# A change to a kernel

A Trainium2 kernel in raw Bass. Each change is traced through the code before it is run; then its result is given, and at the end why.

## The inputs

From the reference program:

~~~python
D_MODEL = 1024
BATCH = 1
SEQ = 512
DEPTH = 2
GRID_W = 64
CTX_LEN = 256
FOUR_GROUPS = 4
FOUR_GC = D_MODEL // 8
FOUR_WIDTH = FOUR_GROUPS * FOUR_GC
NA_HEADS = 8
NA_HEAD_DIM = D_MODEL // 16
NA_WIDTH = NA_HEADS * NA_HEAD_DIM
NA_WIN_ROWS = 8
NA_WIN_COLS = 16
POOL_SIZES = (2, 4, 8, 16)
POOL_GC = D_MODEL // len(POOL_SIZES)
MLP_HIDDEN = 4 * D_MODEL
N_MOD = 6
RMS_EPS = 1e-6
N_EVEN = (DEPTH + 1) // 2
N_ODD = DEPTH // 2
DEPTH_2 = 1
MEM_LEN = 256
HEAD_DIM = 64
NSA_HEADS = D_MODEL // 128
NSA_KV_HEADS = NSA_HEADS // 4
NSA_GROUP = NSA_HEADS // NSA_KV_HEADS
NSA_WIDTH = NSA_HEADS * HEAD_DIM
NSA_KV_WIDTH = NSA_KV_HEADS * HEAD_DIM
CMP_BLOCK = 32
CMP_STRIDE = 16
CMP_HIDDEN = 2 * HEAD_DIM
SLC_BLOCK = 64
N_SELECT = 8
WINDOW = 256
NSA_QBLOCK = SLC_BLOCK
GLA_HEADS = 4
GLA_DK = 64
GLA_DV = 128
GLA_KEY_WIDTH = GLA_HEADS * GLA_DK
GLA_VAL_WIDTH = GLA_HEADS * GLA_DV
GLA_GATE_RANK = 16
GLA_TAU = 16.0
GLA_CHUNK = 64
XATTN_HEADS = 4
XATTN_HEAD_DIM = 128
def setup_inputs(seed=0):
    out = dict(first_inputs(seed))
    for name, value in second_inputs(seed + 1).items():
        if name != "x":
            out[name + "_2"] = value
    return out
def setup_inputs(seed=0):
    import zlib
    import numpy as np
    out = dict(_drawn_inputs(seed))
    spreads = {}
    factors = {'norm1_g': 5.687,
     'q_norm_g': 8.0,
     'k_norm_g': 8.0,
     'rpb': 8.0,
     'ln_mix_g_2': 7.952,
     'nsa_gate_b_2': 8.0,
     'cmp_pos_k_2': 8.0,
     'cmp_w1_k_2': 6.755,
     'cmp_w2_k_2': 6.883,
     'cmp_pos_v_2': 7.015,
     'gla_b_alpha_2': 4.514,
     'gla_norm_g_2': 8.0,
     'ln_x_g_2': 8.0,
     'ln_mem_g_2': 8.0,
     'ln_ffn_g_2': 20.102,
     'conv_b_2': 26.399,
     'ln_final_g_2': 7.958}
    for name, (base, spread) in spreads.items():
        noise = np.random.default_rng([zlib.crc32(name.encode()), seed]).standard_normal(out[name].shape)
        drawn = base * np.exp(spread * noise) if base else spread * noise
        out[name] = __import__('jax').numpy.asarray(drawn.astype(out[name].dtype))
    for name, factor in factors.items():
        out[name] = (out[name] * factor).astype(out[name].dtype)
    return out
~~~

## The kernel

This version passes the check below. Parts that the changes do not touch are left out, as marked.

~~~python
from contextlib import ExitStack
import numpy as np
import concourse.bass as bass
from concourse import mybir
ALU = mybir.AluOpType
ACT = mybir.ActivationFunctionType
F32 = mybir.dt.float32
F32R = mybir.dt.float32r
I32 = mybir.dt.int32
X = mybir.AxisListType.X
P = 128
D = 1024
# ... lines 13 to 15 left out
TT = S // P
LT = L // P
HID = 4 * D
HD = 64
NH = 8
# ... lines 21 to 43 left out
def host_constants():
# ... lines 45 to 52 left out
    halves = np.kron(np.eye(2), np.ones((HD, HD))).astype(np.float32)
# ... lines 54 to 114 left out
def build(nc, a, out, stop=99, dumps=None):
# ... lines 116 to 181 left out
    with ExitStack() as ctx:
# ... lines 183 to 237 left out
        pt_na = [at(f"pt_na{i}", [P, 6, P], X0 + 56 + 3 * i) for i in range(2)]
        o_na = at("o_na", [P, TT, S], X0 + 63)
# ... lines 240 to 263 left out
        w2 = at("w2", [P, 2, HD], B0 + 117.25)
        ghid = at("ghid", [P, 4, 32], B0 + 118)
        kcm = at("kcm", [P, NCMP + 1], B0 + 118.5)
        vcm = at("vcm", [NCMP, 2, HD], B0 + 118.75)
# ... lines 268 to 307 left out
        ps = ctx.enter_context(nc.psum_tensor("ps", [P, 8, S], F32))
# ... lines 309 to 342 left out
        na_s, na_max, na_exp, na_t, na_pt, na_pv, na_o = [sem(f"na_{x}") for x in
# ... lines 344 to 403 left out
        NUNIT = NH * TT
# ... lines 405 to 415 left out
        def pieces_after(n):
            return range(PIECES * n // NUNIT, PIECES * (n + 1) // NUNIT)
# ... lines 418 to 440 left out
        def _(sp):
            for dst, src in ((ident, "k_ident"), (halves, "k_halves")):
                sp.dma_start(dst[:, :], a[src]).then_inc(consts_loaded, 16)
            for t, (names, tensor) in enumerate(((ROWS0, 0), (ROWS1, 1), (ROWS2, 2))):
                r = 0
                for name, n in names:
                    if name in ("qg", "kg"):
                        src = a["q_norm_g" if name == "qg" else "k_norm_g"]
                        sp.dma_start(rows[r:r + 1, t, 0:HD], src).then_inc(rows_loaded, 16)
                        sp.dma_start(rows[r:r + 1, t, HD:P], src).then_inc(rows_loaded, 16)
# ... lines 451 to 553 left out
            for n in range(second, n1 + 1):
# ... lines 555 to 558 left out
                if n == G["vb"]["panels"][0]:
                    for x, c in enumerate("kv"):
                        for half in range(2):
                            r = slice(HD * half, HD * half + HD)
                            sp.dma_start(w1[r, x, :, :],
                                         a[f"cmp_w1_{c}_2"][0].rearrange("(g l d) n -> g d l n", g=2, d=HD)[half])\
# ... lines 565 to 576 left out
            sp.wait_ge(ns_s, NUNIT)
# ... lines 578 to 592 left out
        def _(pe):
# ... lines 594 to 675 left out
                    at_ = 0
                    for t, rr in enumerate((ROWS0, ROWS1, ROWS2)):
                        r = sum(n for _, n in rr)
                        ins = nc.tensor.transpose(ps[:, 4, at_:at_ + r], rows[0:r, t, :], ident[0:r, 0:r])
                        at_ += r
                    ins.then_inc(rows_turned, 1)
                    pe.wait_ge(ones_set, 1)
            norm_sum(MEM)
            pe.wait_ge(tok_kept, 16)
            pe.wait_ge(col_ready, 1)
            gemm("xk", by_feature(uc, L), when_normed(MEM))
            mod_columns(0)
            mod_columns(1)
            gemm("xv", by_token(uc))
            if stop <= 0:
                return
            mod_columns(2)
            mod_columns(3)
            norm_sum(CTX)
            pe.wait_ge(root_ready, CTX + 1)
            norm_sum(X1)
            pe.wait_ge(root_ready, X1 + 1)
            gemm("f", by_feature(u), when_normed(X1))
            gemm("q", by_feature(u))
            gemm("k", by_feature(u))
            gemm("kc", by_feature(uc, L))
            gemm("v", by_token(u))
            gemm("vc", by_token(uc))
            if stop <= 1:
                return
            after_groups(pe, "vc")
            for n in range(10):
                pe.wait_ge(hn_sq, n + 1)
                if n >= 2:
                    pe.wait_ge(hn_root, n - 1)
                nc.tensor.matmul(ps[:, 6 + n % 2, :], halves[:, :], sq[:, n % 2, :], start=True, stop=True)\
                  .then_inc(hn_sum, 1)
            pe.wait_ge(four_loaded, 48)
            for g in range(4):
                for x in range(2):
                    ins = nc.tensor.matmul(ps[:, g // 2, 256 * (g % 2) + P * x:256 * (g % 2) + P * x + P],
                                           dft_c[:, x, :], w_four[:, g, :], start=True, stop=True)
            ins.then_inc(cw_done, 1)
            pe.wait_ge(cw_ready, 1)
            for g in range(4):
                if g >= 1:
                    pe.wait_ge(z_ready, 2 * g)
                for m in range(TT):
                    ins = nc.tensor.matmul(ps[:, 2 + m // 2, 256 * (m % 2):256 * (m % 2) + 256],
                                           f_t[:, g, P * m:P * m + P], cw[:, g, :], start=True, stop=True)
                    if m % 2:
                        ins.then_inc(z_done, 1)
                pe.wait_ge(z_ready, 2 * g + 2)
                if g >= 2:
                    pe.wait_ge(four_kept, g - 1)
                for x in range(2):
                    for m in range(TT):
                        ins = nc.tensor.matmul(ps[:, 4 + g % 2, :], z[g % 2][:, m, P * x:P * x + P],
                                               dft[:, x, m, :], start=(x == 0 and m == 0), stop=(x == 1 and m == 3))
                ins.then_inc(four_done, 1)
            if stop <= 2:
                return
            pe.wait_ge(qk_ready, 10)
            pe.wait_ge(four_kept, 4)
            def na_scores(n):
                hh, i = n // TT, n % TT
                b = 2 * (n % 2)
                if n >= 2:
                    pe.wait_ge(na_exp, n - 1)
                q = (q_t, q_o)[hh % 2][:, hh // 2, P * i:P * i + P]
                nc.tensor.matmul(ps[:, b, :], q, k_t[:, hh // 2, :], start=True, stop=True)
                nc.tensor.matmul(ps[:, b + 1, 0:L], q, kc_t[:, hh // 2, :], start=True, stop=True).then_inc(na_s, 1)
            def na_turn(n):
                pe.wait_ge(na_exp, n + 1)
                if n >= 1:
                    pe.wait_ge(na_pt, n)
                for j in range(6):
                    ins = nc.tensor.transpose(ps[:, 4 + j // 4, P * (j % 4):P * (j % 4) + P],
                                              p_na[n % 2][:, P * j:P * j + P], ident[:, :])
                ins.then_inc(na_t, 1)
# ... lines 756 to 766 stand in the diff
            na_scores(1)
            for n in range(NUNIT):
                if n + 2 < NUNIT:
# ... lines 770 to 779 stand in the diff
                return
            def turn_out(o, n0):
                for j in range(4):
                    for i in range(TT):
                        ins = nc.tensor.transpose(ps[:, j, P * i:P * i + P], o[:, i, P * j:P * j + P], ident[:, :])
                    ins.then_inc(ot_turned, 1)
            pe.wait_ge(na_o, NUNIT)
            turn_out(o_na, 0)
            pe.wait_ge(mod_ready, 2)
            pe.wait_ge(ot_kept, 4)
            for j in range(2):
                gemm(f"o{j}", by_feature(u))
            def mlp(l, n):
                after_groups(pe, MADE_BY[n][0])
                norm_sum(n)
                pe.wait_ge(root_ready, n + 1)
                def when_hidden(c):
                    return lambda k: pe.wait_ge(a_ready, 32 * l + 4 * c + k + 1)
                gemm(f"m{l}a0", by_feature(u), when_normed(n))
                for c in range(8):
                    if c < 7:
                        gemm(f"m{l}a{c + 1}", by_feature(u))
                    x = lambda k, c=c: (a_hi[c % 2][:, k, :], a_lo[c % 2][:, k, :])
                    gemm(f"m{l}b{c}0", by_feature(x), when_hidden(c))
                    gemm(f"m{l}b{c}1", by_feature(x))
            mlp(0, X2)
            if stop <= 4:
                return
            after_groups(pe, MADE_BY[Y1][0])
            norm_sum(Y1)
            pe.wait_ge(root_ready, Y1 + 1)
            n = G["p0"]["panels"][0]
            hi = part_panel(w_hi, n).rearrange("p (k n) -> p k n", k=8)
            lo = part_panel(w_lo, n).rearrange("p (k n) -> p k n", k=8)
            pe.wait_ge(w_lo_ready, n + 1)
            for j in range(2):
                for m in range(4):
                    g = 2 * j + m // 2
                    c = slice(P * (m % 2), P * (m % 2) + P)
                    pe.wait_ge(pooled_ready, g + 1)
                    for kk in range(2):
                        todo = three_w(ps[:, G[f"p{j}"]["bank0"] + m, :], hi[:, 2 * g + kk, c], lo[:, 2 * g + kk, c],
                                       *u(2 * g + kk))
                        for x, (dst, l_, r_) in enumerate(todo):
                            ins = nc.tensor.matmul(dst, l_, r_, start=(kk == 0 and x == 0), stop=(kk == 1 and x == 2))
                    ins.then_inc(tile_done, 1)
            if stop <= 5:
                return
            mlp(1, Y2)
            if stop <= 6:
                return
            after_groups(pe, MADE_BY[MIX][0])
            norm_sum(MIX)
            pe.wait_ge(root_ready, MIX + 1)
            def window_and_gates(m, k, hi, lo, b):
                w = P if m < 2 else 3 * NH
                c = slice(P * m, P * m + w)
                return three_w(ps[0:w, b + m, :], hi[:, c], lo[:, c], *u(k))
            gemm("qa", by_feature(u), when_normed(MIX))
            gemm("kv1", by_feature(u))
            gemm("kv2", window_and_gates)
            gemm("qkb", by_feature(u))
            gemm("vb", by_token(u))
            gemm("rb", by_feature(u))
            gemm("al", by_feature(u))
            if stop <= 7:
                return
            after_groups(pe, "al")
            pe.wait_ge(cmp_loaded, 16 * 10)
            for x in range(2):
                ins = nc.tensor.transpose(ps[:, 6, 32 * x:32 * x + 32], pos_rows[:, x, :], ident[0:32, 0:32])
            ins.then_inc(pos_turned, 1)
            for x in range(2):
                for i in range(TT):
                    nc.tensor.transpose(ps[:, (7, 4)[x], P * i:P * i + P], v_t[:, x, P * i:P * i + P], ident[:, :])
            for i in range(TT):
                ins = nc.tensor.transpose(ps[:, 5, 24 * i:24 * i + 24], gate_t[:, P * i:P * i + P],
                                          ident[0:3 * NH, 0:3 * NH])
            ins.then_inc(v_turned, 1)
            for x in range(2):
# ... lines 860 to 868 left out
            for half in range(2):
                r = slice(HD * half, HD * half + HD)
# ... lines 871 to 900 left out
            def ns_values(n):
                hh, i = n // TT, n % TT
                c = slice(HD * (hh // 4), HD * (hh // 4) + HD)
# ... lines 904 to 908 left out
                for j in range(i + 1):
                    nc.tensor.matmul(ps[:, b, 0:HD], pt[:, j, :], vs[:, j, c], start=(j == 0), stop=(j == i))
                nw = min(i + 1, 3)
                for j in range(nw):
                    nc.tensor.matmul(ps[:, b, HD:2 * HD], pt[:, 4 + j, :], vw[:, i + 1 - nw + j, c],
                                     start=(j == 0), stop=(j == nw - 1))
                nc.tensor.matmul(ps[:, b, 2 * HD:3 * HD], pt[0:NCMP, 7, :], vcm[:, hh // 4, :],
# ... lines 916 to 918 left out
            for n in range(NUNIT):
                if n + 2 < NUNIT:
# ... lines 921 to 924 left out
            ns_values(NUNIT - 1)
            pe.wait_ge(ns_o, NUNIT)
# ... lines 927 to 941 left out
            def gla_head(hh):
                p, r = hh // 2, slice(HD * (hh % 2), HD * (hh % 2) + HD)
# ... lines 944 to 963 left out
            for c in range(NCH - 1):
                for hh in range(4):
                    p, half = hh // 2, hh % 2
                    r = slice(CHUNK * (c % 2), CHUNK * (c % 2) + CHUNK)
                    ins = nc.tensor.matmul(ps[HD * half:HD * half + HD, 2 * p + c % 2, P * (c // 2):P * (c // 2) + P],
                                           kst[r, c // 2, HD * hh:HD * hh + HD], vb[r, c // 2, P * hh:P * hh + P],
                                           start=True, stop=True)
            ins.then_inc(inc_done, 1)
            for hh in range(4):
                p, r = hh // 2, slice(HD * (hh % 2), HD * (hh % 2) + HD)
# ... lines 974 to 1064 left out
        def _(act):
# ... lines 1066 to 1163 left out
            def head_root(n):
# ... lines 1165 to 1167 left out
                nc.scalar.activation(ga[:, n % 2, :], ps[:, 6 + n % 2, :], ACT.Sqrt, bias=eps[:, :], scale=1.0 / HD)\
# ... lines 1169 to 1189 left out
            def na_keep(n):
# ... lines 1191 to 1193 left out
                nc.scalar.copy(pt_na[n % 2][:, :, :].rearrange("p a b -> p (a b)"),
# ... lines 1195 to 1199 left out
            for n in range(NUNIT):
                if n + 1 < NUNIT:
# ... lines 1202 to 1254 left out
            group("qa", copy_to(lambda m: qa_t[:, m, :], scale=HD ** -0.5))
# ... lines 1256 to 1295 left out
            for n in range(NUNIT):
                if n + 1 < NUNIT:
# ... lines 1298 to 1398 left out
        def _(pool):
# ... lines 1400 to 1454 left out
            for x, (own, other) in enumerate(((ks_t, ks_o), (kw_t, kw_o))):
                nc.gpsimd.memset(other[0:HD, :], 0.0).then_inc(keys_apart, 1)
                pool.wait_ge(keys_apart, 3 * x + 1)
                nc.gpsimd.tensor_copy(other[HD:P, :], own[HD:P, :]).then_inc(keys_apart, 1)
                pool.wait_ge(keys_apart, 3 * x + 2)
                nc.gpsimd.memset(own[HD:P, :], 0.0).then_inc(keys_apart, 1)
# ... lines 1461 to 1474 left out
        def _(dve):
# ... lines 1476 to 1552 left out
                for n, t0, src, l, name in jobs:
                    c0 = COL[name] + 8 * l
                    ins = nc.vector.scalar_tensor_tensor(gcol[:, n, :], modc[:, l, t0:t0 + 8, src], 1.0,
                                                         col[:, c0:c0 + 8], ALU.add, ALU.mult)
                if rest:
                    c0 = COL["pool_scale"]
                    ins = nc.vector.tensor_tensor(gcol[:, 6, :], modc[:, 1, 16:24, 0], col[:, c0:c0 + 8], ALU.mult)
                ins.then_inc(mod_ready, 1)
                dve.wait_ge(mod_ready, int(rest) + 1)
            def residual(name, j, gate_of=None):
                g = G[name]
                if g["d"] > 4:
                    dve.wait_ge(free_d, g["d"] - 4)
                for m in range(4):
                    dve.wait_ge(tile_done, g["tile0"] + m + 1)
                    k = 4 * j + m
                    src = ps[:, g["bank0"] + m, :]
                    if gate_of:
                        ins = nc.vector.scalar_tensor_tensor(h[:, k, :], src, gate_of(k), h[:, k, :], ALU.mult, ALU.add)
                    else:
                        ins = nc.vector.tensor_tensor(h[:, k, :], src, h[:, k, :], ALU.add)
                    ins.then_inc(free_d, 1)
            norm(MEM)
            dve.wait_ge(silu_ready, 2)
            for mk in range(FIRST_K):
                add_mod(mk)
            if stop <= 0:
                return
            modulation(False)
            norm(CTX)
            norm(X1)
            if stop <= 1:
                return
            for x in range(2):
                ins = nc.vector.scalar_tensor_tensor(gcol[:, 7, x:x + 1], col[:, COL["qg"]:COL["qg"] + 1], HD ** -0.5,
                                                     halves[:, HD * x:HD * x + 1], ALU.mult, ALU.mult)
            link(ins)
            for n in range(10):
                dve.wait_ge(hn_root, n + 1)
                link(nc.vector.reciprocal(tmp[:, n % 2, :], ga[:, n % 2, :]))
                x = q_t[:, n, :] if n < 4 else k_t[:, n - 4, :] if n < 8 else kc_t[:, 2 * n - 16:2 * n - 14, :]
                g = gcol[:, 7, 0:1] if n < 4 else col[:, COL["kg"]:COL["kg"] + 1]
                r = tmp[:, n % 2, :]
                if n >= 8:
                    r = r.rearrange("p (a b) -> p a b", a=2)
                if n < 4:
                    link(nc.vector.scalar_tensor_tensor(q_o[:, n, :], x, gcol[:, 7, 1:2], r, ALU.mult, ALU.mult))
                nc.vector.scalar_tensor_tensor(x, x, g, r, ALU.mult, ALU.mult).then_inc(qk_ready, 1)
            dve.wait_ge(cw_done, 1)
            nc.vector.tensor_copy(cw[:, :, :].rearrange("p a b -> p (a b)"),
                                  ps[:, 0:2, :].rearrange("p a b -> p (a b)")).then_inc(cw_ready, 1)
            for g in range(4):
                dve.wait_ge(four_hi, g + 1)
                nc.vector.tensor_tensor(u_lo[:, g, :], ps[:, 4 + g % 2, :], u_hi[:, g, :].bitcast(F32), ALU.subtract)\
                   .then_inc(four_kept, 1)
            if stop <= 2:
                return
            dve.wait_ge(pad_loaded, 32)
            dve.wait_ge(pad_set, 1)
            nc.vector.tensor_copy(pad[:, 48:79], rpb_in[:, ::-1]).then_inc(pad_set, 1)
            def bias_ready(hh):
                dve.wait_ge(gb_loaded[hh % 2], 32 * (hh // 2 + 1))
                nc.vector.tensor_tensor(gb[hh % 2][:, :, :], gb[hh % 2][:, :, :],
                                        near[:, :].unsqueeze(1).broadcast_to([P, 14, GRID]), ALU.add)\
                   .then_inc(gb_ready, 1)
            def na_scores(n):
                hh, i, b = n // TT, n % TT, 2 * (n % 2)
                dve.wait_ge(na_s, n + 1)
                dve.wait_ge(gb_ready, hh + 1)
                if n >= 2:
                    dve.wait_ge(na_t, n - 1)
                nc.vector.tensor_tensor_reduce(p_na[n % 2][:, 0:S].rearrange("p (a b) -> p a b", b=GRID),
                                               ps[:, b, :].rearrange("p (a b) -> p a b", b=GRID),
                                               gb[hh % 2][:, 6 - 2 * i:14 - 2 * i, ::-1],
                                               1.0, NEG, ALU.add, ALU.max, stats[:, 0, n:n + 1])
                link(nc.vector.reduce_max(stats[:, 1, n:n + 1], ps[:, b + 1, 0:L], X))
                nc.vector.tensor_scalar(stats[:, 4, n:n + 1], stats[:, 0, n:n + 1], stats[:, 1, n:n + 1], -1.0,
                                        ALU.max, ALU.mult).then_inc(na_max, 1)
            def na_out(n):
                hh, i = n // TT, n % TT
# ... lines 1633 to 1639 stand in the diff
            for n in range(NUNIT):
                if n + 1 < NUNIT:
# ... lines 1642 to 1652 stand in the diff
                return
            def turned_lo(which, hi, lo):
                for j in range(4):
                    dve.wait_ge(ot_hi, 4 * which + j + 1)
                    nc.vector.tensor_tensor(lo(j), ps[:, j, :], hi(j).bitcast(F32), ALU.subtract).then_inc(ot_kept, 1)
            turned_lo(0, lambda j: u_hi[:, 4 + j, :], lambda j: u_lo[:, 4 + j, :])
            for j in range(2):
                residual(f"o{j}", j, lambda k: g_mod(0, False, k))
            def mlp(l, n):
                norm(n)
                def hidden(c):
                    g = G[f"m{l}a{c}"]
                    for m in range(4):
                        t = 32 * l + 4 * c + m
                        dve.wait_ge(free_a, g["a"] - 4 + m + 1)
                        link(nc.vector.tensor_tensor(sq[:, m % 2, :], tmp[:, m % 2, :], tmp[:, m % 2, :], ALU.mult))
                        dve.wait_ge(a_hi_ready, t + 1)
                        nc.vector.tensor_tensor(a_lo[c % 2][:, m, :], sq[:, m % 2, :],
                                                a_hi[c % 2][:, m, :].bitcast(F32), ALU.subtract).then_inc(a_ready, 1)
                hidden(0)
                for c in range(8):
                    if c < 7:
                        hidden(c + 1)
                    for j in range(2):
                        residual(f"m{l}b{c}{j}", j, lambda k: g_mod(l, True, k))
            mlp(0, X2)
            if stop <= 4:
                return
            for k in range(KT):
                nc.vector.memset(up[:, k, 0:8], 0.0)
                nc.vector.memset(up[:, k, 8 + S:16 + S], 0.0)
            norm(Y1)
            dve.wait_ge(n_ready, 8 * Y1 + 8)
            dve.wait_ge(cnt_loaded, 16)
            for g in range(4):
                src, reach = up[:, 2 * g:2 * g + 2, :], 1
                a0, a1 = 1, S + 16
                link(nc.vector.tensor_tensor(win[0][:, :, a0:a1], src[:, :, a0 - 1:a1 - 1], src[:, :, a0:a1], ALU.add))
                now = 0
                for _ in range(g):
                    a0, a1 = a0 + reach, a1 - reach
                    link(nc.vector.tensor_tensor(win[1 - now][:, :, a0:a1], win[now][:, :, a0 - reach:a1 - reach],
                                                 win[now][:, :, a0 + reach:a1 + reach], ALU.add))
                    now, reach = 1 - now, 2 * reach
                link(nc.vector.tensor_tensor(win[1 - now][:, :, 0:S], win[now][:, :, 8:8 + S],
                                             cnt[:, g:g + 1, :].broadcast_to([P, 2, S]), ALU.mult))
                if g:
                    dve.wait_ge(pooled_hi, g)
                nc.vector.tensor_tensor(tmp[:, :, :], win[1 - now][:, :, 0:S], src[:, :, 8:8 + S], ALU.subtract)\
                   .then_inc(pooled, 1)
                dve.wait_ge(pooled_hi, g + 1)
                nc.vector.tensor_tensor(u_lo[:, 2 * g:2 * g + 2, :], tmp[:, :, :],
                                        u_hi[:, 2 * g:2 * g + 2, :].bitcast(F32), ALU.subtract).then_inc(pooled_ready, 1)
            for j in range(2):
                residual(f"p{j}", j, lambda k: gcol[:, 6, k:k + 1])
            if stop <= 5:
                return
            mlp(1, Y2)
            if stop <= 6:
                return
            norm(MIX)
            if stop <= 7:
                return
            dve.wait_ge(pos_turned, 1)
            link(nc.vector.tensor_copy(pos[:, :, :].rearrange("p a b -> p (a b)"), ps[:, 6, 0:64]))
            dve.wait_ge(free_a, G["al"]["a"])
            for x in range(2):
                for hh in range(2):
                    src = slice(HD * hh, HD * hh + HD)
                    for g in range(2):
                        ins = nc.vector.tensor_tensor(
                            kpos[x][HD * g:HD * g + HD, hh, 0:16 * NCMP].rearrange("p (n l) -> p n l", l=16),
                            kcv_t[src, x, 16 * g:16 * g + 16 * NCMP].rearrange("p (n l) -> p n l", l=16),
                            pos[src, x, 16 * g:16 * g + 16].unsqueeze(1).broadcast_to([HD, NCMP, 16]), ALU.add)
                    ins.then_inc(kpos_ready, 1)
            dve.wait_ge(v_turned, 1)
            for x in range(2):
                nc.vector.tensor_copy((vs, vw)[x][:, :, :].rearrange("p a b -> p (a b)"), ps[:, (7, 4)[x], :])
            nc.vector.tensor_copy(gate[:, :, :].rearrange("p a b -> p (a b)"), ps[:, 5, 0:96]).then_inc(v_kept, 1)
            dve.wait_ge(v_kept, 1)
            dve.wait_ge(cmp_done, 1)
            lower, upper = slice(0, HD), slice(HD, P)
            nc.vector.memset(kcm[upper, :], 0.0)
            nc.vector.memset(kcm_o[lower, :], 0.0)
            nc.vector.tensor_copy(kcm[lower, 0:NCMP], ps[lower, 4, 0:NCMP])
            nc.vector.tensor_copy(kcm_o[upper, 0:NCMP], ps[upper, 4, 0:NCMP])
            nc.vector.tensor_copy(vcm[:, :, :].rearrange("p a b -> p (a b)"), ps[0:NCMP, 5, 0:P])
            dve.wait_ge(tab_loaded, 32)
            for i in range(TT):
                ins = nc.vector.tensor_scalar(gate[:, i, 0:24:3], gate[:, i, 0:24:3], valid[:, i:i + 1], None, ALU.mult)
            ins.then_inc(cmp_ready, 1)
            dve.wait_ge(cmp_ready, 1)
            def ns_scores(n):
                hh, i, b = n // TT, n % TT, 2 * (n % 2)
                ws, ww = P * (i + 1), P * min(i + 1, 3)
                t = ntab[hh % 2]
                pr = p_nsa[n % 2]
                dve.wait_ge(ns_s, n + 1)
                dve.wait_ge(tab_ready, hh + 1)
                if n >= 2:
                    dve.wait_ge(ns_t, n - 1)
                for x, (dst, src, bias) in enumerate((
                        (pr[:, 896:896 + NCMP], ps[:, b + 1, 384:384 + NCMP],
                         t[:, 896 + NCMP * i:896 + NCMP * i + NCMP]),
                        (pr[:, 0:ws], ps[:, b, 0:ws], t[:, S - ws:S]),
                        (pr[:, S:S + ww], ps[:, b + 1, 0:ww], t[:, 896 - ww:896]))):
                    ins = nc.vector.tensor_tensor_reduce(dst, src, bias, 1.0, 3.0e38 * -1, ALU.add, ALU.max,
                                                         stats[:, x, n:n + 1])
                link(ins)
                nc.vector.tensor_scalar(stats[:, 0:3, n], stats[:, 0:3, n], -1.0, None, ALU.mult).then_inc(ns_max, 1)
            def ns_out(n):
                hh, i, b = n // TT, n % TT, 6 + n % 2
                dve.wait_ge(ns_pv, n + 1)
                c = stats[:, 3:6, n]
                link(nc.vector.reciprocal(c, c))
                link(nc.vector.tensor_tensor(c, c, gate[:, i, 3 * hh:3 * hh + 3], ALU.mult))
                o = o_nsa[:, i, HD * hh:HD * hh + HD]
                link(nc.vector.tensor_scalar(o, ps[:, b, 0:HD], stats[:, 4, n:n + 1], None, ALU.mult))
                link(nc.vector.scalar_tensor_tensor(o, ps[:, b, HD:2 * HD], stats[:, 5, n:n + 1], o, ALU.mult, ALU.add))
                nc.vector.scalar_tensor_tensor(o, ps[:, b, 2 * HD:3 * HD], stats[:, 3, n:n + 1], o, ALU.mult, ALU.add)\
                   .then_inc(ns_o, 1)
            ns_scores(0)
# ... lines 1775 to 1782 stand in the diff
                return
            dve.wait_ge(gz_log, 1)
            for p in range(2):
                ins = nc.vector.tensor_scalar(ga[:, p, :], ps[:, p, :],
                                              col[:, COL["b_alpha"] + p:COL["b_alpha"] + p + 1], 0.0, ALU.add, ALU.min)
            link(ins)
            link(nc.vector.tensor_tensor(la[0][:, :, :], ga[:, :, :], gt[:, :, :], ALU.subtract))
            def chunks(t):
                return t[:, :, :].rearrange("p a (c j) -> p (a c) j", j=CHUNK)
            now, reach = 0, 1
            while reach < CHUNK:
                x, y_ = chunks(la[now]), chunks(la[1 - now])
                nc.vector.tensor_copy(y_[:, :, 0:reach], x[:, :, 0:reach])
                ins = nc.vector.tensor_tensor(y_[:, :, reach:], x[:, :, reach:], x[:, :, :CHUNK - reach], ALU.add)
                now, reach = 1 - now, 2 * reach
                if reach < CHUNK:
                    link(ins)
            ins.then_inc(gla_b, 1)
            dve.wait_ge(gla_b, 1)
            b = chunks(la[0])
            nc.vector.tensor_tensor(chunks(la[1]), b[:, :, CHUNK - 1:CHUNK].broadcast_to([P, 2 * NCH, CHUNK]), b,
                                    ALU.subtract).then_inc(gla_b, 1)
            dve.wait_ge(gla_e, 1)
            nc.vector.scalar_tensor_tensor(qd[:, :, :], qkb[:, 0:2, :], HD ** -0.5, ga[:, :, :], ALU.mult, ALU.mult)\
               .then_inc(gla_qk, 1)
            dve.wait_ge(gla_e, 2)
            nc.vector.tensor_tensor(kd[:, :, :], qkb[:, 2:4, :], gt[:, :, :], ALU.mult).then_inc(gla_qk, 1)
            dve.wait_ge(gla_e, 3)
            nc.vector.tensor_tensor(ks[:, :, :], qkb[:, 2:4, :], ga[:, :, :], ALU.mult).then_inc(gla_qk, 1)
            dve.wait_ge(kst_done, 1)
            nc.vector.tensor_copy(kst[:, :, :].rearrange("p a b -> p (a b)"),
                                  ps[:, 2:4, :].rearrange("p a b -> p (a b)")).then_inc(kst_ready, 1)
            dve.wait_ge(inc_done, 1)
            dve.wait_ge(gla_e, 4)
            for c in range(NCH - 1):
                for p in range(2):
                    inc = ps[:, 2 * p + c % 2, P * (c // 2):P * (c // 2) + P]
                    if c == 0:
                        ins = nc.vector.tensor_copy(st[:, p, 1, :], inc)
                    else:
                        ins = nc.vector.scalar_tensor_tensor(st[:, p, c + 1, :], st[:, p, c, :], dec[:, p, c:c + 1],
                                                             inc, ALU.mult, ALU.add)
                if c < NCH - 2:
                    link(ins)
            ins.then_inc(st_ready, 1)
            dve.wait_ge(att_zero, 2)
            dve.wait_ge(gmask_loaded, 16)
            def gla_attention(hh):
                dve.wait_ge(att_done, hh + 1)
                if hh >= 2:
                    dve.wait_ge(go_done, hh - 1)
                nc.vector.copy_predicated(att[hh % 2][:, :, :], gmask[:, :].unsqueeze(1).broadcast_to([P, TT, P]),
                                          ps[:, 4 + hh % 2, :].rearrange("p (a b) -> p a b", a=TT))\
                   .then_inc(att_ready, 1)
            def gla_norm(hh):
                o = ps[:, 6 + hh % 2, :]
                t = tmp[:, hh % 2, :]
                dve.wait_ge(go_root, hh + 1)
                link(nc.vector.reciprocal(rstd[:, :], root[:, :]))
                link(nc.vector.scalar_tensor_tensor(t, o, col[:, COL["gla_norm"]:COL["gla_norm"] + 1], rstd[:, :],
                                                    ALU.mult, ALU.mult))
                nc.vector.tensor_tensor(t, t, rb[:, hh, :], ALU.mult).then_inc(go_t, 1)
                dve.wait_ge(go_hi, hh + 1)
                nc.vector.tensor_tensor(og_lo[:, hh, :], t, og_hi[:, hh, :].bitcast(F32), ALU.subtract)\
                   .then_inc(go_ready, 1)
            gla_attention(0)
            for hh in range(4):
                if hh < 3:
                    gla_attention(hh + 1)
                gla_norm(hh)
            if stop <= 9:
                return
            for j in range(2):
                gn, gg = G[f"bn{j}"], G[f"bg{j}"]
                for m in range(4):
                    dve.wait_ge(tile_done, gn["tile0"] + m + 1)
                    nc.vector.tensor_tensor(mixn[:, m, :], ps[:, gn["bank0"] + m, :], mg[4 * j + m][:, :], ALU.mult)\
                       .then_inc(free_d, 1)
                for m in range(4):
                    dve.wait_ge(tile_done, gg["tile0"] + m + 1)
                    k = 4 * j + m
                    nc.vector.tensor_tensor(tmp[:, m % 2, :], ps[:, gg["bank0"] + m, :], mg[8 + k][:, :], ALU.mult)\
                       .then_inc(free_d, 1)
                    dve.wait_ge(free_d, gg["d"] - 4 + m + 1)
                    nc.vector.tensor_tensor(tmp[:, m % 2, :], tmp[:, m % 2, :], mixn[:, m, :], ALU.add)\
                       .then_inc(mix_t, 1)
                    dve.wait_ge(mix_hi, k + 1)
                    nc.vector.tensor_tensor(u_lo[:, k, :], tmp[:, m % 2, :], u_hi[:, k, :].bitcast(F32), ALU.subtract)\
                       .then_inc(mix_ready, 1)
            for j in range(2):
                residual(f"ow{j}", j)
            if stop <= 10:
                return
            norm(XAT)
            def xa_max_of(n):
                dve.wait_ge(xa_s, n + 1)
                link(nc.vector.reduce_max(stats[:, 0, n:n + 1], ps[:, n % 2, 0:L], X))
                nc.vector.tensor_scalar(stats[:, 1, n:n + 1], stats[:, 0, n:n + 1], -1.0, None, ALU.mult)\
                   .then_inc(xa_max, 1)
            def xa_out(n):
                hh, i = n // TT, n % TT
                dve.wait_ge(xa_pv, n + 1)
                link(nc.vector.reciprocal(stats[:, 3, n:n + 1], stats[:, 2, n:n + 1]))
                nc.vector.tensor_scalar(o_x[:, i, P * hh:P * hh + P], ps[:, 4 + n % 2, 0:P], stats[:, 3, n:n + 1],
                                        None, ALU.mult).then_inc(xa_o, 1)
            xa_max_of(0)
# ... lines 1889 to 1896 stand in the diff
                residual(f"xo{j}", j)
            if stop <= 11:
                return
            norm(FF)
            for c, nt in enumerate(FC):
                gu, gg = G[f"fu{c}"], G[f"fg{c}"]
                for m in range(nt):
                    t = 4 * c + m
                    src = ps[:, gu["bank0"] + m, :]
                    w0 = COL["conv_w"] + t
                    dve.wait_ge(c_ready, t + 1)
                    link(nc.vector.scalar_tensor_tensor(cv[:, m, 1:], src[:, :S - 1], col[:, w0 + FT:w0 + FT + 1],
                                                        cv[:, m, 1:], ALU.mult, ALU.add))
                    nc.vector.scalar_tensor_tensor(cv[:, m, 2:], src[:, :S - 2], col[:, w0:w0 + 1], cv[:, m, 2:],
                                                   ALU.mult, ALU.add).then_inc(free_d, 1)
                for m in range(nt):
                    t = 4 * c + m
                    dve.wait_ge(tile_done, gg["tile0"] + m + 1)
                    dve.wait_ge(c_gelu, t + 1)
                    nc.vector.tensor_tensor(tmp[:, m % 2, :], ps[:, gg["bank0"] + m, :], ub[:, m, :], ALU.mult)\
                       .then_inc(free_d, 1)
                    dve.wait_ge(f_hi, t + 1)
                    nc.vector.tensor_tensor(a_lo[c % 2][:, m, :], tmp[:, m % 2, :],
                                            a_hi[c % 2][:, m, :].bitcast(F32), ALU.subtract).then_inc(f_pair, 1)
                for j in range(2):
                    residual(f"fd{c}{j}", j)
            if stop <= 12:
                return
            norm(FIN)
            for n in range(2 * TT):
                i, half = n // 2, n % 2
                dve.wait_ge(out_turned, n + 1)
                if i >= 2 and half == 0:
                    dve.wait_ge(out_stored[i % 2], 16 * (i // 2))
                nc.vector.tensor_copy(y_out[i % 2][:, 512 * half:512 * half + 512], ps[:, n % 4, :]).then_inc(out_kept, 1)
_OUT = (1, S, D)
def kernel(**inputs):
    import concourse.bacc as _bacc
    from concourse.bass_utils import run_bass_kernel_spmd as _run
    nc = _bacc.Bacc("TRN2", target_bir_lowering=False, num_devices=1)
    arrays, aps = {}, {}
    for name, value in {**inputs, **host_constants()}.items():
        value = np.ascontiguousarray(value)
        arrays[f"in_{name}"] = value
        aps[name] = nc.dram_tensor(f"in_{name}", value.shape, mybir.dt.from_np(value.dtype), kind="ExternalInput").ap()
    out = nc.dram_tensor("out_y", _OUT, F32, kind="ExternalOutput").ap()
    build(nc, aps, out)
    r = _run(nc, [arrays], core_ids=[0])
    return r.results[0]["out_y"]
~~~

## The check

Each version is built for the chip and then run in the instruction-level simulator with its race detector on. The run must end, and the outputs must be finite and agree with the reference within bounds. A version can fail by a data race, a semaphore race, a deadlock, NaN or inf, wrong values, a read of memory that it has not written, or a refusal by the build. The simulator fills memory that was never written with NaN and refuses most reads of bytes that still belong to an earlier tile.

## Change 1, to the kernel above

~~~diff
--- before.py
+++ after.py
@@ -756,11 +756,11 @@
             def na_values(n):
                 hh = n // TT
                 pe.wait_ge(na_pt, n + 1)
-                if n >= 1:
-                    pe.wait_ge(na_o, n)
+                if n >= 2:
+                    pe.wait_ge(na_o, n - 1)
                 for j in range(6):
                     val = v[:, j, HD * hh:HD * hh + HD] if j < TT else vc[:, j - TT, HD * hh:HD * hh + HD]
-                    ins = nc.tensor.matmul(ps[:, 6, HD * (n % 8):HD * (n % 8) + HD], pt_na[n % 2][:, j, :], val,
+                    ins = nc.tensor.matmul(ps[:, 6 + n % 2, 256:256 + HD], pt_na[n % 2][:, j, :], val,
                                            start=(j == 0), stop=(j == 5))
                 ins.then_inc(na_pv, 1)
             na_scores(0)
@@ -770,10 +770,14 @@
                     na_scores(n + 2)
                 na_turn(n)
                 for c in columns_after(n - 1):
+                    read = n - 3 + n % 2
+                    if read > 0:
+                        pe.wait_ge(na_o, read + 1)
                     mod_columns(c)
                 if n:
                     na_values(n - 1)
             na_values(NUNIT - 1)
+            pe.wait_ge(na_o, NUNIT)
             for c in columns_after(NUNIT - 1):
                 mod_columns(c)
             if stop <= 3:
@@ -1633,7 +1637,7 @@
                 dve.wait_ge(na_pv, n + 1)
                 link(nc.vector.tensor_tensor(stats[:, 5, n:n + 1], stats[:, 2, n:n + 1], stats[:, 3, n:n + 1], ALU.add))
                 link(nc.vector.reciprocal(stats[:, 6, n:n + 1], stats[:, 5, n:n + 1]))
-                nc.vector.tensor_scalar(o_na[:, i, HD * hh:HD * hh + HD], ps[:, 6, HD * (n % 8):HD * (n % 8) + HD],
+                nc.vector.tensor_scalar(o_na[:, i, HD * hh:HD * hh + HD], ps[:, 6 + n % 2, 256:256 + HD],
                                         stats[:, 6, n:n + 1], None, ALU.mult).then_inc(na_o, 1)
             bias_ready(0)
             na_scores(0)
@@ -1642,11 +1646,12 @@
                     na_scores(n + 1)
                 if n % TT == 1 and n // TT + 1 < NH:
                     bias_ready(n // TT + 1)
-                if n:
-                    na_out(n - 1)
+                if n >= 2:
+                    na_out(n - 2)
                 for x in pieces_after(n):
                     for mk in (2 * x, 2 * x + 1):
                         add_mod(FIRST_K + mk)
+            na_out(NUNIT - 2)
             na_out(NUNIT - 1)
             modulation(True)
             if stop <= 3:
@@ -1775,8 +1780,9 @@
             for n in range(NUNIT):
                 if n + 1 < NUNIT:
                     ns_scores(n + 1)
-                if n:
-                    ns_out(n - 1)
+                if n >= 2:
+                    ns_out(n - 2)
+            ns_out(NUNIT - 2)
             ns_out(NUNIT - 1)
             turned_lo(1, lambda j: on_hi[:, j, :], lambda j: on_lo[:, j, :])
             if stop <= 8:
@@ -1889,8 +1895,9 @@
             for n in range(4 * TT):
                 if n + 1 < 4 * TT:
                     xa_max_of(n + 1)
-                if n:
-                    xa_out(n - 1)
+                if n >= 2:
+                    xa_out(n - 2)
+            xa_out(4 * TT - 2)
             xa_out(4 * TT - 1)
             turned_lo(2, lambda j: xo_hi[:, j, :], lambda j: xo_lo[:, j, :])
             for j in range(2):
~~~

### Trace

1. Hunks in order.
 - PE `na_values`: wait becomes `na_o >= n - 1` for n >= 2; output moves from bank 6, columns 64*(n%8), to bank `6 + n % 2`, columns 256:320.
 - PE loop: a wait on `na_o >= read + 1` before each `mod_columns(c)`, and `na_o >= NUNIT` before the last ones.
 - DVE `na_out`: reads the new place.
 - DVE NA loop: `na_out(n - 2)` in trip n, then outs 30 and 31 after the loop.
 - DVE NSA loop: `ns_out` delayed by one trip. DVE cross-attention loop: `xa_out` delayed by one trip.

2. Addresses. Writer `ps[:, 6 + n % 2, 256:256 + HD]` and reader `ps[:, 6 + n % 2, 256:256 + HD]` agree. Columns 256..319 fp32 are bytes 1024..1279 of a 2048-byte bank, so each output lies in one bank. VectorE takes one PSUM tensor input with an SBUF [P,1] scalar, which is legal; the output `o_na` is SBUF as before.

3. Reuse of a values bank. Unit 0 uses bank 6, unit 1 bank 7, unit 2 bank 6. `na_values(2)` waits `na_o >= 1`, so out 0 has completed. `na_values(3)` waits 2, so out 1 is done. `na_values(31)` waits 30, so out 29 is done. `na_o` is incremented only by `na_out`, on one in-order engine, in order 0, 1, ..., 31. PE writing one bank while DVE reads the other is allowed; the Trainium skill says that collisions are per bank and quadrant.

4. First use of banks 6 and 7. Head norms used both in full. PE waits `qk_ready >= 10` before NA; each of those increments follows `hn_root`, the ACT read of that bank. Values 0 and 1 therefore need no `na_o` wait for earlier norm reads. Banks 0 to 5 are used by NA scores (0:512 and 0:256 of pairs) and the transposes (bank 4, and 0:256 of bank 5), so none overlaps 6 or 7.

5. Does `mod_columns` collide with the new use of bank 7? Its body is left out. The old values filled all 512 columns of bank 6, and the new wait selects odd units, which points to bank 7 as its home; that is an inference. In PE trip n, values 0..n-2 have been issued; the waits below apply in trips that have columns. Trip 3: issued 0, 1; read = 3-3+1 = 1, wait `na_o >= 2`, out 1 done. Trip 4: issued 0..2, latest odd 1; read = 4-3+0 = 1, same wait. Trip 5: read = 3, wait 4. Trip 17: read = 15, wait 16, the latest odd issued. Trip 31: read = 29, wait 30. Trips 1 and 2: read is -1, and no odd unit has been issued. The guard `read > 0` thus skips nothing needed. After the loop, value 31 sits in bank 7 and `pe.wait_ge(na_o, NUNIT)` covers its read.

6. Do values destroy the sums kept in bank 7? `start=True` clears written bits over the bank but not data, as the Trainium skill's PSUM page states. PE issues in program order, and `mod_columns` calls are not interleaved inside a values group. If each column sum is closed within its call, a cleared bit costs nothing. `modc` is indexed by layer 2, 48 tiles and 2 sources, 192 values, which would end below column 256. Placement and closure are in left-out lines, so this stays a residual risk.

7. Could the new PE wait lock with DVE? For odd n, PE trip n, if it has columns, waits out n-2, which DVE now issues in its own trip n. Trip 3, if it has columns: PE needs `na_o >= 2`. DVE trip 3 first does `na_scores(4)`: needs `na_s >= 5`, made by PE's `na_scores(4)` in trip 2 (n + 2 = 4); needs `na_t >= 3`, made by `na_turn(2)` in PE trip 2. Then `na_out(1)` needs `na_pv >= 2`, from `na_values(1)` in PE trip 2. All precede the wait, so no cycle through the scores.

8. What about `add_mod` in DVE trip n-1, before out n-2? A cycle would arise if it waited for `columns_after(n - 1)`, which PE runs in trip n. Printed evidence on direction: DVE runs all FIRST_K `add_mod` calls before its `stop <= 0` return, following `silu_ready`, while PE runs `mod_columns(2)` and `(3)` only after its own return. So `add_mod` does not wait for its own columns; it produces what the PE sums. PE trip n needs pieces of DVE trip n-1, which precede out n-2 on the same queue. That is consistent.

9. Could `add_mod` wait for an accumulator freed by older columns? PE runs two column groups before the `stop <= 0` point, which fits two buffers. A call in DVE trip d may then need columns from PE trip d or earlier. PE trip d needs only out d-2, issued in DVE trip d ahead of the pieces. Only a need for columns of the same trip's own pieces would lock; two buffers make that unlikely, though PIECES and `columns_after` are left out.

10. The end of the NA loop. DVE trip 31: no scores, out 29 (`na_pv >= 30`, PE trip 30), then pieces 31. Out 30 needs values 30, PE trip 31. Values 31 needs out 29, done. Out 31 needs values 31. PE then waits 32 and sums the last columns; DVE enters `modulation(True)` only after out 31, so it does not block that wait. It terminates.

11. Statistics. `na_out(n)` reads `stats` columns n at 2 and 3 and writes 5 and 6, each per unit; scores of later units use other columns. A delay overwrites nothing. `link` still stands on the sum and reciprocal.

12. NSA delay. DVE trip n needs `ns_s >= n + 2` and `ns_t >= n`. The `ns_values` wait is left out. Suppose its strictest form: values n-1 needs out n-2. By the same trip pattern that out is in DVE trip n and needs values n-2 from PE trip n-1, so it would still progress. `ns_out` uses bank 6 + n%2 and per-unit stats; `stats[:, 0:3, n]` and `3:6` do not meet another unit. All 32 outs run: 0..29 in the loop, then 30, 31.

13. Cross-attention: 16 units, outs 0..13 in the loop, then 14 and 15. Stats are per unit, banks are 4 + n%2. Scores for n+1 do not depend on outs in the printed DVE code. The PE wait is left out; the two-bank layout suits a lag of two.

14. Weighing: the riskiest new access is the odd units' bank 7 beside `mod_columns`. The line `pe.wait_ge(na_o, read + 1)` covers every odd read, with the final `na_o >= NUNIT` wait closing unit 31. Remaining doubt is a hidden reader of bank 7 during NA, or a hidden accumulator wait. The printed lines support a pass.

Verdict before the run: it passes the check (chance of passing: 84 in 100).

### Result

The version passed the check.

## Why change 1 passed

A near version deadlocked:

~~~text
DeadlockException: Deadlock detected!
simulate(): machine quiescent with 10 timeline(s) still parked — deadlock:
  Core 0: DVE waits for PE, PE waits for DVE.
  Core 0: DVE is stuck at I-14267 (TensorTensor, kernel.py:1638): na_pv (Sem165) is 3 and must be >= 4. PE I-1889 (Matmult, kernel.py:763) would add 1, but comes 16 instructions after I-1871, where PE is stuck; 28 more instructions would add to it.
  Core 0: PE is stuck at I-1871 (EventSemaphore, just before kernel.py:659): na_o (Sem166) is 3 and must be >= 4. DVE I-14271 (TensorScalarPtr, kernel.py:1640) would add 1, but comes 2 instructions after I-14267, where DVE is stuck; 28 more instructions would add to it.
[cut]
~~~

From that version to this one:

~~~diff
--- before.py
+++ after.py
@@ -771,5 +771,5 @@
                 na_turn(n)
                 for c in columns_after(n - 1):
-                    read = n - 1 - n % 2
+                    read = n - 3 + n % 2
                     if read > 0:
                         pe.wait_ge(na_o, read + 1)
~~~

The place most easily broken is the wait before `mod_columns(c)` in PE trip n. At that point values 0 to n-2 have been issued, because `na_values(n - 1)` follows the columns in the same trip. The newest odd unit issued is n-2 for odd n and n-3 for even n, which is exactly `read = n - 3 + n % 2`.

The near version's `n - 1 - n % 2` gives the same value for odd n but n-1 for even n. The message fits trip 4: `na_pv` is 3, so values 0, 1 and 2 are done. There the old formula gives read 3 and a wait for `na_o` 4. That needs `na_out(3)`, which waits for `na_pv` 4, which only `na_values(3)` supplies, 16 instructions behind the stuck wait. The present line gives read 1 and a wait for 2. In trip 5 it gives 3, with values 3 already issued.

The deciding rule comes from the code: the PE queue may wait only for outs whose values it has already issued. Reuse of the values banks is held by `pe.wait_ge(na_o, n - 1)`, and the last odd unit by `pe.wait_ge(na_o, NUNIT)`. That `mod_columns` uses bank 7 is likely, but its body is not printed.

On a chip. No chip run of this version is shown, and a pass in the simulator leaves that open.

The trace in hindsight. The forecast was right. Step 5 decided it by counting the values issued before the wait: 0 to 2 in trip 4, wait 2. Step 7 added the matching DVE trip. Steps 5 and 6 inferred the bank and columns of `mod_columns`; steps 8 and 9 inferred the direction and buffering between it and `add_mod`; steps 12 and 13 lacked the PE waits of the other two loops. The pass shows in the simulator that these hide no lock, race or wrong value, but does not confirm the inferred layout.

To carry over. When a wait for a consumer is placed ahead of a producer on the same queue, count for both parities which units that queue has already issued. A wait for a unit issued later in the same trip locks both engines.
